# A change to a kernel

A Trainium2 kernel in raw Bass. Each change is traced through the code before it is run; then its result is given, and at the end why.

## The inputs

From the reference program:

~~~python
D_MODEL = 1024
BATCH = 1
SEQ = 512
DEPTH = 1
POOL_WINDOWS = (2, 4, 8, 16)
POOL_GROUPS = len(POOL_WINDOWS)
POOL_GROUP_W = 128
POOL_W = POOL_GROUPS * POOL_GROUP_W
N_HEADS = 8
HEAD_DIM = 64
N_KV_GROUPS = 2
HEADS_PER_GROUP = N_HEADS // N_KV_GROUPS
ATTN_W = N_HEADS * HEAD_DIM
KV_W = N_KV_GROUPS * HEAD_DIM
N_KV_SLOTS = 6
N_NSA_BRANCHES = 3
CMP_BLOCK = 32
CMP_STRIDE = 16
CMP_HIDDEN = 128
SEL_BLOCK = 64
N_SELECT = 16
WINDOW = 512
QUERY_CHUNK = 16
ROPE_THETA = 500000.0
ROT_DIM = HEAD_DIM // 4
N_MERGE = 2
D_FF = 2816
CONV_WIDTH = 3
IN_W = POOL_W + ATTN_W + N_KV_SLOTS * KV_W + N_HEADS * N_NSA_BRANCHES + N_MERGE * D_MODEL
RMS_EPS = 1e-6
NEG_INF = -1e30
SEL_FORCE = 1e9
DEPTH_2 = 2
CHUNK = 64
Q_BLOCK = 128
EPS = 1e-6
GLA_HEADS = 4
GLA_DK = 64
GLA_DV = 128
GLA_RANK = 16
GLA_TAU = 16.0
DSA_HEADS = 4
DSA_HD = 128
IDX_HEADS = 8
IDX_HD = 64
TOPK_MAX = 256
DIFF_HEADS = 4
DIFF_HD = 64
BR_W = 512
N_BRANCH = 3
N_IN = int(sum(SIZES))
F32 = jnp.float32
def setup_inputs(seed=0):
    out = dict(first_inputs(seed))
    for name, value in second_inputs(seed + 1).items():
        if name != "x":
            out[name + "_2"] = value
    return out
def setup_inputs(seed=0):
    import zlib
    import numpy as np
    out = dict(_drawn_inputs(seed))
    spreads = {}
    factors = {'q_norm_g': 8.0,
     'k_norm_g': 8.0,
     'conv_b': 8.0,
     'norm_g_2': 2.858,
     'gla_ba_2': 2.958,
     'gla_norm_g_2': 7.579,
     'dsa_qn_g_2': 8.0,
     'dsa_kn_g_2': 8.0,
     'diff_qn_g_2': 8.0,
     'diff_kn_g_2': 8.0,
     'diff_lq1_2': 3.294,
     'diff_lk1_2': 8.0,
     'diff_lk2_2': 8.0}
    for name, (base, spread) in spreads.items():
        noise = np.random.default_rng([zlib.crc32(name.encode()), seed]).standard_normal(out[name].shape)
        drawn = base * np.exp(spread * noise) if base else spread * noise
        out[name] = jnp.asarray(drawn.astype(out[name].dtype))
    for name, factor in factors.items():
        out[name] = (out[name] * factor).astype(out[name].dtype)
    return out
~~~

## The kernel

This version passes the check below. Parts that the changes do not touch are left out, as marked.

~~~python
from contextlib import ExitStack
import numpy as np
import concourse.bass as bass
from concourse import mybir
F32 = mybir.dt.float32
F32R = mybir.dt.float32r
BF16 = mybir.dt.bfloat16
I32 = mybir.dt.int32
ALU = mybir.AluOpType
ACT = mybir.ActivationFunctionType
AX = mybir.AxisListType
P = 128
S = 512
D = 1024
KT = D // P
QT = S // P
# ... lines 17 to 28 left out
LAYERS = 2
CHUNK = 2048
OFF = (0, 128, 384, 768)
STEP = 384
# ... lines 33 to 38 stand in the diff
V_QG, V_KG = 124, 125
V_PE = 128
V_GLA, V_DQ, V_DK, V_CQ, V_CK = 192, 194, 196, 198, 200
V_LAM = 202
V_ROPE = 210
NVEC = 274
# ... lines 45 to 50 left out
NCST = 506
M_ID, M_TRI, M_CH, M_CMP = 0, 128, 256, 384
NMSK = 512
# ... lines 54 to 66 left out
def positions(sections):
    at, c, t = {}, 0, 0
    for name, n, per in sections:
        at[name] = (c, n, t, per)
        c += n
        t += n * per
    return at, c, t
# ... lines 74 to 86 left out
def two_block_kernel(nc, x_in, pos_in, w_in, vec_in, cst_in, msk_in, cmpw_in, small_in, out):
    with ExitStack() as ctx:
        def sb(name, shape, dt):
            return ctx.enter_context(nc.sbuf_tensor(name, shape, dt))
        def sem(name):
            return ctx.enter_context(nc.semaphore(name))
# ... lines 93 to 97 left out
        work = sb("work", [P, 15360], F32)
        vec, cst, msk = sb("vec", [P, NVEC], F32), sb("cst", [P, NCST], F32), sb("msk", [P, NMSK], BF16)
# ... lines 100 to 103 left out
        ps = [ctx.enter_context(nc.psum_tensor(f"ps{i}", [P, S], F32)) for i in range(2)]
        pt = [ctx.enter_context(nc.psum_tensor(f"pt{i}", [P, S], F32)) for i in range(2)]
        po = [ctx.enter_context(nc.psum_tensor(f"po{i}", [P, S], F32)) for i in range(2)]
        def wv(at, *dims):
            n = int(np.prod(dims))
            v = work[:, at:at + n]
# ... lines 110 to 127 left out
        idb = msk[:, M_ID:M_ID + P]
# ... lines 129 to 149 left out
        sc_ready, mx_ready, ex_done = sem("sc_ready"), sem("mx_ready"), sem("ex_done")
# ... lines 151 to 178 left out
        p_ready, x_back, yp_lo, kcd_ready = sem("p_ready"), sem("x_back"), sem("yp_lo"), sem("kcd_ready")
# ... lines 180 to 305 left out
        def act_tiles(act, name, l, evacuate, only=None):
# ... lines 307 to 324 left out
        def dve_next(dve, name, l, after=None):
# ... lines 326 to 345 left out
        def swap_tile(n):
            name, l, at = (("cmp", None, 1), ("up0", None, 3), ("iq", 0, 3), ("iq", 1, 3))[n]
# ... lines 348 to 420 left out
        def act_root(act, n):
            act.wait_ge(ss_done, n + 1)
            nc.scalar.activation(stat[:, 40:44], ps[0][:, 0:QT], ACT.Sqrt, scale=1.0 / D,
                                 bias=con(C_EPS)).then_inc(root_ready, 1)
# ... lines 425 to 461 left out
        pnmx = [nst[:, 64 + 8 * x:72 + 8 * x] for x in range(2)]
        psum_ = [nst[:, 80 + 8 * x:88 + 8 * x] for x in range(2)]
# ... lines 464 to 492 left out
        qr = [[rv(5120 + 1024 * b + 512 * y, 512) for y in range(2)] for b in range(2)]
        kr = [[rv(7168 + 1024 * b + 512 * y, 512) for y in range(2)] for b in range(2)]
# ... lines 495 to 512 left out
        p2_f = [wv(13568 + 512 * b, S) for b in range(2)]
# ... lines 514 to 531 left out
        def attn(s):
            return wv(10240 + EVEN * (s % 2), EVEN)
        def turned_attn(s, kb):
            p = attn(s)[:, P * kb + STEP * kb:]
            return bass.AP(p.tensor, p.offset, [p.ap[0], [STEP, QT - kb], [1, P]])
        def low_no(v):
            l = (v - U1) // 8
            return 4 * (U1 + 4 * l + v - U1 - 8 * l)
# ... lines 540 to 543 left out
        def pe_scores(pe, u, i, q, k, rows, mask):
            w = P * (i + 1)
            if 4 * u + i >= 2:
                pe.wait_ge(ex_done, 4 * u + i - 1)
            bank = ps[i % 2]
            three(bank[:, 0:w], [x[rows, i * P:i * P + P] for x in q], [x[rows, 0:w] for x in k], True, False)
            at, mk = mask(i)
            nc.tensor.matmul(bank[:, at:w], idb, mk, start=False, stop=True).then_inc(sc_ready, 1)
        def dve_max(dve, u, i):
            dve.wait_ge(sc_ready, 4 * u + i + 1)
            nc.vector.tensor_reduce(nmx[u % 2][:, i:i + 1], ps[i % 2][:, 0:P * (i + 1)], AX.X, ALU.max,
                                    negate=True).then_inc(mx_ready, 1)
        def act_exp(act, u, i, dst):
            w = P * (i + 1)
            act.wait_ge(mx_ready, 4 * u + i + 1)
            nc.scalar.activation(dst[:, OFF[i]:OFF[i] + w], ps[i % 2][:, 0:w], ACT.Exp, bias=nmx[u % 2][:, i:i + 1],
                                 accum_out=rsum[u % 2][:, i:i + 1]).then_inc(ex_done, 1)
        def make_diag(diag, factor):
            return nc.vector.tensor_tensor(diag, ident.unsqueeze(1).broadcast_to([P, QT, P]),
# ... lines 563 to 593 stand in the diff
            cols = slice(2 * i0, 2 * i1)
            nc.vector.reciprocal(prcp[:, cols], psum_[s % 2][:, cols])
            dve.drain()
            gate = g_f[:, i0:i1, 3 * t + 1 + b:3 * t + 14 + b:12]
            r = prcp[:, cols].rearrange("p (i g) -> p i g", g=2)
            nc.vector.tensor_tensor(r, r, gate, ALU.mult)
            dve.drain()
            for i in range(i0, i1):
                for g in range(2):
                    piece = p_buf(s, g)[:, OFF[i]:OFF[i] + P * (i + 1)]
                    last = nc.vector.tensor_scalar(piece, piece, prcp[:, 2 * i + g:2 * i + g + 1], None, ALU.mult)
            return last
        def turned(s, g, kb, i):
            return p_buf(s, g)[:, OFF[i] + kb * P:OFF[i] + kb * P + P]
        def pe_turn_pair(pe, s, kb):
            if kb == 0:
                pe.wait_ge(p_ready, s + 1)
            n = 8 * s + 2 * kb
            for g in range(2):
                if n >= 2:
                    pe.wait_ge((pt_hi, pt_lo)[g], n)
                for i in range(kb, QT):
                    last = nc.tensor.transpose(pt[g][:, (i - kb) * P:(i - kb + 1) * P],
                                               p_buf(s, g)[:, OFF[i] + kb * P:OFF[i] + kb * P + P], ident)
# ... lines 618 to 628 left out
        def pe_pv_pair(pe, s, kb):
            t, b, w = s // 2, s % 2, S - P * kb
            if kb == 0 and b == 0:
                if t == 0:
                    pe.wait_ge(kcd_ready, 2)
                    pe.wait_ge(vn_in, 2)
                else:
                    pe.wait_ge(o_out, 2 * t)
            pe.wait_ge(pt_hi, 8 * s + 2 * kb + 2)
            pe.wait_ge(pt_lo, 8 * s + 2 * kb + 2)
            for i in range(kb, QT):
                for g in range(2):
                    at = P * b + 64 * g
                    last = nc.tensor.matmul(po[g][y_rows(g), i * P:i * P + P], v32[:, kb, at:at + 64], turned(s, g, kb, i),
                                            start=(b + kb + i == 0), stop=False)
                    if kb == QT - 1:
                        last.then_inc(pv_done, 1)
            if kb == QT - 1 and b == 1:
                if t == 0:
                    pe.wait_ge(ct_out, 2)
                for g in range(2):
                    rows = slice(32 * t, 32 * t + 32)
                    nc.tensor.matmul(po[g][y_rows(g), :], vc_f[rows, 64 * g:64 * g + 64], ct_f[g][rows, :], start=False,
                                     stop=True).then_inc(o_done, 1)
# ... lines 653 to 674 left out
        def copy_to(dst, func=ACT.Copy, **kw):
# ... lines 676 to 718 left out
        def act_out(act, name, l, dst, norm):
            c0, _, t0, _ = section(name, l)
            par0, slot0 = par_of(name, l)
            for n in range(KT):
                if n < 7:
                    act.wait_ge(mm_done, t0 + n + 1)
                    nc.scalar.activation(dst[:, n, :], pp[(par0 + n) % 2][:, :], ACT.Copy).then_inc(evac, 1)
# ... lines 726 to 752 left out
        U1 = 16
        PAIRS = 8
# ... lines 755 to 776 left out
        def act_tm_tile(act, name, l, n, dst, func=ACT.Copy, convert=True):
# ... lines 778 to 783 left out
            nc.scalar.activation(dst, src, func).then_inc(evac, 1)
# ... lines 785 to 809 left out
        def act_wide(act, name, l, i, dst, func=ACT.Copy):
# ... lines 811 to 814 left out
            nc.scalar.activation(dst, src, func).then_inc(evac, 1)
# ... lines 816 to 833 left out
        def act_t(act, n, dst, bank, gain):
            act.wait_ge(t_done, n + 1)
            nc.scalar.activation(dst, bank[:, :], ACT.Copy, scale=gain).then_inc(t_hi, 1)
# ... lines 837 to 840 left out
        def pe_turn(pe, v, kb, src):
            if kb == 0:
                pe.wait_ge(p_ready, v - U1 + PAIRS + 1)
            pe.wait_ge(pt_lo, low_no(v) + kb - 1)
            for i in range(kb, QT):
                last = nc.tensor.transpose(pt[kb % 2][:, (i - kb) * P:(i - kb + 1) * P],
                                           src[:, OFF[i] + kb * P:OFF[i] + kb * P + P], ident)
            last.then_inc(tr_done, 1)
        def pe_turn_attn(pe, v, s, kb):
            if kb == 0:
                pe.wait_ge(p_ready, v - U1 + PAIRS + 1)
            pe.wait_ge(pt_hi, 4 * v + kb - 1)
            for i in range(kb, QT):
                last = nc.tensor.transpose(pt[kb % 2][:, (i - kb) * P:(i - kb + 1) * P],
                                           attn(s)[:, STEP * i + kb * P:STEP * i + kb * P + P], ident)
# ... lines 856 to 860 left out
        def pe_pv_tm(pe, v, s, kb, bank):
            pe.wait_ge(pt_hi, 4 * v + kb + 1)
            for i in range(kb, QT):
                last = nc.tensor.matmul(bank[:, i * P:i * P + P], attn(s)[:, STEP * i + kb * P:STEP * i + kb * P + P],
# ... lines 865 to 867 left out
        def dot_bank(p, g):
            return (ps, pt)[p % 2][g]
        def pe_dots(pe, l, p):
# ... lines 871 to 876 left out
            for x, y in ((0, 0), (0, 1), (1, 0)):
                for g in range(2):
                    rows = y_rows(g)
                    last = nc.tensor.matmul(dot_bank(p, g)[:, 0:w], iqr[x][rows, hp, i * P:i * P + P], ikr[y][rows, 0:w],
# ... lines 881 to 904 left out
        def dve_topk(dve, i):
# ... lines 906 to 912 left out
                dve.drain()
                nc.vector.match_replace(sc, m8, sc, TAKEN)
            dve.drain()
# ... lines 916 to 947 stand in the diff
            nc.vector.scalar_tensor_tensor(out=c[:, 1:2], in0=c[:, 0:1], scalar=nlam[:, l:l + 1],
                                           in1=sums[:, 2 * i:2 * i + 1], op0=ALU.mult, op1=ALU.mult)
            dve.drain()
            p1 = attn(s)[:, STEP * i:STEP * i + w]
            last = nc.vector.scalar_tensor_tensor(out=p1, in0=p2_f[i % 2][:, 0:w], scalar=c[:, 1:2], in1=p1, op0=ALU.mult,
                                                  op1=ALU.add)
            if i == QT - 1:
                last.then_inc(p_ready, 1)
                nc.vector.reciprocal(r1[s % 2], sums.rearrange("p (i g) -> p i g", g=2)[:, :, 0])
        def dve_scale_row(dve, u, s, i):
            w = P * (i + 1)
            dve.wait_ge(ex_done, 4 * u + i + 1)
# ... lines 960 to 962 left out
            piece = p_of(P_DSA, s % 2)[:, OFF[i]:OFF[i] + w]
            last = nc.vector.tensor_scalar(piece, piece, r, None, ALU.mult)
            if i == QT - 1:
                last.then_inc(p_ready, 1)
        def dve_sums(dve, base, parts, sq, ss):
            for h in range(4):
                dve.wait_ge(ln_sq, base + h + 1)
                last = nc.vector.tensor_reduce(ss[:, parts * 4 * h:parts * 4 * h + 4 * parts],
                                               sq(h).rearrange("p (a d) -> p a d", a=4 * parts), AX.X, ALU.add)
# ... lines 972 to 981 left out
        D_BANKS = (po[0], po[1], ps[0], ps[1])
        def pe_layer(pe, l):
# ... lines 984 to 1006 left out
            tb, v0, u0 = T_LAYER * l, U1 + 8 * l, U1 + 12 * l
# ... lines 1008 to 1012 left out
            for s in range(4 + 1):
                if s < 4:
                    pe.wait_ge(t_lo, tb + 2 * s + 2)
                for i in range(QT):
                    if s < 4:
                        if s == 0 and i >= 1:
                            pe.wait_ge(sel_ready, 3 * l + i)
                        pe_scores(pe, u0 + s, i, qr[s % 2], kr[s % 2], slice(0, P), selected)
# ... lines 1021 to 1048 left out
            pe_t(pe, ps[0], cq_tm[:, 0, :])
            pe_t(pe, ps[1], ck_tm[:, 0, :])
            for p in range(6, 8):
                pe_wide(pe, "cz", l, p)
            for s in range(4 + 1):
                if s < 4:
# ... lines 1055 to 1061 stand in the diff
                    if s >= 2 and i == 0:
                        pe_pv_tm(pe, v0 + s - 2, s - 2, 3, po[s % 2])
                    if s >= 1 and i >= 1:
                        if i == 1:
# ... lines 1066 to 1112 left out
            for c in range(8 + 1):
                for past in (c - 2, c - 1) if c >= 2 and c % 2 == 0 else ():
# ... lines 1115 to 1118 left out
                    for hd in range(4):
                        rows, at = y_rows(hd % 2), P * (hd // 2)
                        bank = D_BANKS[2 * (past % 2) + hd % 2]
                        last = nc.tensor.matmul(bank[:, at:at + P], gq_f[rows, hd // 2, P * i:P * i + P],
                                                st_f[past % 2][rows, hd // 2, :],
                                                start=True, stop=True)
                    last.then_inc(gla_o, 1)
                if c < 8:
                    i = c // 2
                    if c % 2 == 0:
                        for hd in range(4):
                            for b in range(2):
                                rows = y_rows(b)
                                last = nc.tensor.matmul(pt[b][y_rows(hd % 2), P * (hd // 2):P * (hd // 2) + P],
                                                        kd_f[rows, i, 64 * hd:64 * hd + 64],
                                                        gv_f[rows, i, P * hd:P * hd + P], start=True, stop=True)
# ... lines 1135 to 1147 left out
        def act_layer(act, l):
# ... lines 1149 to 1196 left out
            nc.scalar.activation(ln_root[:, 0:32], ln_ss[:, 0:32], ACT.Sqrt, scale=1.0 / P,
                                 bias=con(C_EPS)).then_inc(ln_rt, 1)
            act_tiles(act, "bgate", l, copy_to(merged, ACT.Sigmoid))
            tb, v0, u0 = T_LAYER * l, U1 + 8 * l, U1 + 12 * l
            c0, _, t0, _ = section("bz", l)
            par0, slot0 = par_of("bz", l)
            for n in range(4):
                if n == 3:
                    act_t(act, tb, qr[0][0], po[0], col(V_DQ + l))
                    act_t(act, tb + 1, kr[0][0], po[1], col(V_DK + l))
# ... lines 1207 to 1210 left out
            for s in range(4 + 1):
                for i in range(QT):
# ... lines 1213 to 1220 left out
                    if s < 3 and i == 1:
                        act_t(act, tb + 2 * s + 2, qr[(s + 1) % 2][0], po[s % 2], col(V_DQ + l))
                    if s < 3 and i == 2:
                        act_t(act, tb + 2 * s + 3, kr[(s + 1) % 2][0], po[s % 2], col(V_DK + l))
# ... lines 1225 to 1247 left out
            nc.scalar.activation(ln_root, ln_ss, ACT.Sqrt, scale=1.0 / 64, bias=con(C_EPS)).then_inc(ln_rt, 1)
# ... lines 1249 to 1252 left out
            act_t(act, tb, qr[0][0], ps[0], col(V_CQ + l))
            act_t(act, tb + 1, kr[0][0], ps[1], col(V_CK + l))
# ... lines 1255 to 1257 left out
            par0, slot0 = par_of("cgate", l)
            for s in range(4 + 1):
                for i in range(QT):
# ... lines 1261 to 1267 stand in the diff
                        act_turned_attn(act, v0 + s - 1, s - 1, i)
                    if s < 3 and i == 1:
                        act_t(act, tb + 2 * s + 2, qr[(s + 1) % 2][0], po[s % 2], col(V_CQ + l))
                    if s < 3 and i == 2:
                        act_t(act, tb + 2 * s + 3, kr[(s + 1) % 2][0], po[s % 2], col(V_CK + l))
# ... lines 1273 to 1283 left out
            nc.scalar.activation(ln_root[:, 0:16], ln_ss[:, 0:16], ACT.Sqrt, scale=1.0 / P,
                                 bias=con(C_EPS)).then_inc(ln_rt, 1)
# ... lines 1286 to 1300 left out
            nc.scalar.activation(za, za, ACT.Exp, scale=-1.0)
            act.drain()
            nc.scalar.activation(za, za, ACT.Ln, bias=con(C_ONES1)).then_inc(g_exp, 1)
            act_tiles(act, "gq", l, copy_to(gq_f, scale=0.125))
            act.wait_ge(suf_done, l + 1)
            for x in range(2):
                nc.scalar.activation(za_f[:, 2 * x:2 * x + 2, :].rearrange("p a b -> p (a b)"), pt[x][:, :], ACT.Exp)
            nc.scalar.activation(dec_f, po[0][:, 0:16].rearrange("p (a b) -> p a b", a=2), ACT.Exp)
            act.drain().then_inc(decayed, 1)
            act_branch(act, "cbr", l, POST_BR(l, 1), br2_f)
            for c in range(8 + 1):
# ... lines 1312 to 1315 left out
                for past in (c - 2, c - 1) if c >= 2 and c % 2 == 0 else ():
                    i, rows = past // 2, y_rows(past % 2)
                    act.wait_ge(gla_o, 8 * l + past + 1)
                    for g in range(2):
                        bank = D_BANKS[2 * (past % 2) + g]
                        dst = a_f[rows, i, :].rearrange("p (h g d) -> p h g d", h=2, g=2)[:, :, g, :]
                        last = nc.scalar.activation(dst, bank[rows, 0:256].rearrange("p (h d) -> p h d", h=2), ACT.Copy)
# ... lines 1323 to 1329 left out
            nc.scalar.activation(ln_root[:, 0:16], ln_ss[:, 0:16], ACT.Sqrt, scale=1.0 / P,
                                 bias=con(C_EPS)).then_inc(ln_rt, 1)
# ... lines 1332 to 1377 left out
        def dve_layer(dve, l):
# ... lines 1379 to 1392 left out
            nc.vector.tensor_tensor(ik_f, ik_f, ps[1][:, :], ALU.mult).then_inc(ik_scaled, 1)
# ... lines 1394 to 1422 left out
            tb, v0, u0 = T_LAYER * l, U1 + 8 * l, U1 + 12 * l
            dve_t(dve, tb, qr[0], po[0], col(V_DQ + l))
            dve_t(dve, tb + 1, kr[0], po[1], col(V_DK + l))
            c0, slot0 = section("cq", l)[0], par_of("cq", l)[1]
            for s in range(4 + 1):
                for i in range(QT):
# ... lines 1429 to 1438 left out
                    if s < 3 and i == 1:
                        dve_t(dve, tb + 2 * s + 2, qr[(s + 1) % 2], po[s % 2], col(V_DQ + l))
                    if s < 3 and i == 2:
                        dve_t(dve, tb + 2 * s + 3, kr[(s + 1) % 2], po[s % 2], col(V_DK + l))
# ... lines 1443 to 1451 left out
            def key_sums(j):
                if j < 4:
                    dve.wait_ge(ln_sq, 16 * l + 12 + j + 1)
                    nc.vector.tensor_reduce(ln_ss[:, 32 + 8 * j:40 + 8 * j], sq_c(4 + j).rearrange("p (a d) -> p a d", a=8),
                                            AX.X, ALU.add)
# ... lines 1457 to 1467 left out
            tb, v0 = tb + 8, v0 + 4
            dve_t(dve, tb, qr[0], ps[0], col(V_CQ + l))
            dve_t(dve, tb + 1, kr[0], ps[1], col(V_CK + l))
# ... lines 1471 to 1484 stand in the diff
                        dve_t(dve, tb + 2 * s + 2, qr[(s + 1) % 2], po[s % 2], col(V_CQ + l))
                    if s < 3 and i == 2:
                        dve_t(dve, tb + 2 * s + 3, kr[(s + 1) % 2], po[s % 2], col(V_CK + l))
# ... lines 1488 to 1567 left out
        def dve_y_dsa(dve, l, s):
            dve.wait_ge(pv_done, U1 + 8 * l + s + 1)
            nc.vector.tensor_tensor(z_b[:, s, :], po[s % 2][:, :], z_b[:, s, :], ALU.mult).then_inc(y_ready, 1)
        def dve_o_diff(dve, l, s):
            dve.wait_ge(pv_done, U1 + 8 * l + 4 + s + 1)
# ... lines 1573 to 1634 left out
        def _(pe):
# ... lines 1636 to 1661 left out
            for x in range(16):
                for kv in range(2):
                    last = nc.tensor.matmul(ps[kv][hid_rows(kv), 0:P], blk_f[kv][:, x, :], w1_f[:, 16 * kv + x, :],
# ... lines 1665 to 1688 left out
            for t in range(4):
                bank = (pt[0], pt[1], ps[0], ps[1])[t]
# ... lines 1691 to 1714 left out
            pe.wait_ge(kcd_ready, 1)
            pe.wait_ge(q_out, 4)
            for i in range(QT):
# ... lines 1718 to 1721 left out
                seen = msk[:, M_CMP + 32 * i:M_CMP + 32 * i + 32].unsqueeze(1).broadcast_to([P, 8, 32])
                last = nc.tensor.matmul(bank, idb, seen, start=False, stop=(i % 2 == 1))
# ... lines 1724 to 1731 left out
            for s in range(PAIRS + 1):
                if s < PAIRS and s % 2 == 0:
                    pe.wait_ge(ring_in, s // 2 + 1)
                for i in range(QT):
                    if s == PAIRS - 2 and i >= 1:
                        pe.wait_ge(pool_out, i)
# ... lines 1738 to 1747 stand in the diff
                        pe_turn_pair(pe, s - 1, i)
                    if s < PAIRS:
                        pe_tile_part(pe, "mg", None, 2 * s + i // 2, 2 * (i % 2) + 1, 4)
                    else:
                        pe_branch(pe, "merge1", None, lambda k: yp, lambda k, x: pe.wait_ge(yp_lo, 4), [0], [i])
                    if s == PAIRS - 2:
# ... lines 1754 to 1771 stand in the diff
                  late=(MW_X[0:4], MW_X[4:8]))
            for j in range(4):
                pe_raw(pe, 1, "up0", None, j, j)
# ... lines 1775 to 1781 left out
        def _(act):
# ... lines 1783 to 1827 left out
            nc.scalar.activation(lam[:, 4:8], pt[1][:, 0:4], ACT.Exp).then_inc(lam_exp, 1)
# ... lines 1829 to 1837 left out
            for kv in range(2):
                act.wait_ge(hid_done, kv + 1)
                nc.scalar.activation(hid_s[hid_rows(kv), :], ps[kv][hid_rows(kv), 0:P], ACT.Silu).then_inc(hid_silu, 1)
            act.dma_start(poolw, small_in[:, 0:4 * P].rearrange("p (g n) -> p g n", g=4)).then_inc(poolw_in, 16)
            act.wait_ge(tm_summed, 4)
            nc.scalar.activation(hroot[:, 0:32], hss[:, 0:32], ACT.Sqrt, scale=1.0 / 64,
                                 bias=con(C_EPS)).then_inc(tm_root, 1)
# ... lines 1845 to 1864 left out
            nc.scalar.activation(hroot[:, 32:50], hss[:, 32:50], ACT.Sqrt, scale=1.0 / 64,
                                 bias=con(C_EPS)).then_inc(tm_root, 1)
            c0, _, t0, _ = section("vsw")
            par0, slot0 = par_of("vsw", None)
            for n in range(4):
                act_tm_tile(act, "vsw", None, n, v_f[:, n, :])
                if n == 1:
                    for t in range(4):
                        act.wait_ge(tq_done, t + 1)
                        nc.scalar.activation(q_f[:, t, :], (pt[0], pt[1], ps[0], ps[1])[t][:, :], ACT.Copy,
                                             scale=col(V_QG)).then_inc(q_out, 1)
            for b in range(2):
                act.wait_ge(tk_done, b + 1)
                nc.scalar.activation(kr[b][0], po[b][:, :], ACT.Copy, scale=col(V_KG + 1 + b)).then_inc(tk_hi, 1)
# ... lines 1879 to 1882 left out
            last.then_inc(kcd_ready, 1)
# ... lines 1884 to 1886 left out
            nc.scalar.activation(g_f.rearrange("p a b -> p (a b)"), po[0][:, 0:96], ACT.Sigmoid).then_inc(kcd_ready, 1)
            cp = cp_f.rearrange("p i g m -> p (i g m)")
            for x in range(2):
                act.wait_ge(cs_sub, x + 1)
                nc.scalar.activation(cp[:, 512 * x:512 * x + 512], cp[:, 512 * x:512 * x + 512],
                                     ACT.Exp).then_inc(cs_exp, 1)
# ... lines 1893 to 1899 left out
                nc.scalar.activation(br_f[:, tt % 2, :], bank[:, :], ACT.Copy).then_inc(evac, 1)
            for s in range(PAIRS + 1):
                for i in range(QT):
# ... lines 1903 to 1909 stand in the diff
                        for x in range(2, 4):
                            nc.scalar.activation(yp[0][:, x, :], u_f[:, x, :], ACT.Copy).then_inc(yp_hi, 1)
                    if s < PAIRS and i % 2 == 1 and (s, i) != (PAIRS - 1, 3) or s == PAIRS and i == 0:
                        m = 2 * s + i // 2 if s < PAIRS else 15
                        act.wait_ge(mm_done, t0 + m + 1)
                        if m == 15:
                            act.wait_ge(pv_done, 2 * PAIRS - 2)
# ... lines 1917 to 1919 left out
                    if s == PAIRS - 2:
                        act.wait_ge(pool_mm, i + 1)
                        nc.scalar.activation(u_f[:, i, :], ps[i % 2][:, :], ACT.Copy, scale=col(V_PSCALE + i)
                                             ).then_inc(pool_out, 1)
                    if s == PAIRS and i == 0:
                        nc.scalar.activation(wv(4096, 4 * S), wv(4096, 4 * S), ACT.Sigmoid)
                    if s == PAIRS and i >= 1:
                        merge1_tile(i - 1)
                    if s == PAIRS and i == 2:
                        act_next(act, "mg", None, c0 + 7, (slot0 + 7) % 2)
                if s < PAIRS - 1:
# ... lines 1931 to 1945 left out
            for k in range(1, n):
                for m in range(4):
                    tt = 4 * k + m
                    if tt in (4, 6):
                        at = 6144 if tt == 4 else 7424
                        nc.scalar.activation(wv(at, 2 * S), wv(at, 2 * S), ACT.Sigmoid)
# ... lines 1952 to 2045 left out
        def dve_window(dve, g, w, span=1, end=None):
            at = 6 if g < 2 else 4
            src, bufs = u_f[:, g, :], [xT[:, at, :], xT[:, at + 1, :]]
            cur = {1: src, 4: bufs[1], 16: bufs[1]}[span]
            while span < (w if end is None else end):
                dst = bufs[0] if cur is not bufs[0] else bufs[1]
# ... lines 2052 to 2064 left out
        def _(dve):
# ... lines 2066 to 2134 left out
            for x in range(4):
                lo_g, hi_g = col(V_ROPE + ROT * x, 8), col(V_ROPE + ROT * x + 8, 8)
                for y, (table, gain) in enumerate(((cos_t, lo_g), (sin_t, hi_g), (cos_t, hi_g), (sin_t, lo_g))):
                    if x == 0 or x >= 2:
                        dst = rope_t[(0, 3, 1, 2)[x]][y]
                    else:
                        dst = rope_t[3][y]
                    if x == 1:
                        nc.vector.tensor_tensor(dst, table[:, 4, :], gain, ALU.mult)
                    else:
                        nc.vector.tensor_tensor(dst, table[:, 0:4, :], gain.unsqueeze(1).broadcast_to([P, 4, 8]),
# ... lines 2146 to 2155 left out
            for i in range(QT):
                dve.wait_ge(tm_squared, i + 1)
                nc.vector.tensor_reduce(hss[:, 8 * i:8 * i + 8], tm_sq[i % 2].rearrange("p (h d) -> p h d", d=64), AX.X,
# ... lines 2159 to 2171 left out
            for x in range(2):
                dve.wait_ge(tm_squared, 5 + x)
                nc.vector.tensor_reduce(hss[:, 32 + 8 * x:40 + 8 * x], tm_sq[x].rearrange("p (h d) -> p h d", d=64), AX.X,
                                        ALU.add).then_inc(tm_summed, 1)
            dve.wait_ge(tm_squared, 7)
            nc.vector.tensor_reduce(hss[0:N_CMP, 48:50], kc_sq[0:N_CMP, :].rearrange("p (h d) -> p h d", d=64), AX.X,
# ... lines 2178 to 2193 left out
            for b in range(2):
                dve.wait_ge(tk_hi, b + 1)
                nc.vector.scalar_tensor_tensor(out=kr[b][1], in0=po[b][:, :], scalar=col(V_KG + 1 + b),
                                               in1=kr[b][0].bitcast(F32), op0=ALU.mult,
                                               op1=ALU.subtract).then_inc(kr_ready, 1)
            cp = wv(T, 32, 32)
            for x in range(2):
# ... lines 2201 to 2203 left out
                nc.vector.tensor_reduce(mx, c3, AX.X, ALU.max)
# ... lines 2205 to 2208 left out
            c0, n, t0, per = section("mg")
            _, slot0 = par_of("mg", None)
            for s in range(PAIRS + 1):
                for i in range(QT):
# ... lines 2213 to 2223 stand in the diff
                            dve_conv(dve, c0 + s + 1, (slot0 + s - 1) % 2)
                    if s == 0 and i == 1:
                        dve_cmp_scale(dve, cp)
                    if s == 1 and i == 1:
# ... lines 2228 to 2231 left out
                        dve_window(dve, 3, 16, 1, 4)
                    if s == 2 and i == 3:
                        dve_window(dve, 3, 16, 4, 16)
                    if s == 3 and i == 1:
# ... lines 2236 to 2242 stand in the diff
                        dve.wait_ge(yp_hi, x - 1)
                        nc.vector.tensor_tensor(yp[1][:, x, :], u_f[:, x, :], yp[0][:, x, :].bitcast(F32),
                                                ALU.subtract).then_inc(yp_lo, 1)
            dve_conv(dve, c0 + 9, (slot0 + 9) % 2)
# ... lines 2247 to 2260 left out
            for r in range(3):
# ... lines 2262 to 2267 left out
                for k in range(ROUNDS[r]):
                    if r == 0 and k < 2:
                        dve.wait_ge(evac, t0 + 2 * k + 2)
                        for raw in (gp_f, vl_f):
                            nc.vector.tensor_tensor(raw[:, k, :], raw[:, k, :], ps[1][:, :], ALU.mult)
# ... lines 2273 to 2301 left out
        def _(pool):
# ... lines 2303 to 2309 left out
            nc.gpsimd.tensor_copy(msk[:, :], wv(T + 2048, NMSK)).then_inc(msk_done, 1)
            pool.wait_ge(evac, section("vsw")[2] + 4)
            pool.wait_ge(q_out, 1)
            split_pool(pool, qr[0], q_f[:, 0, :]).then_inc(ring_in, 1)
            pool.wait_ge(tm_fin, 4)
            nc.gpsimd.tensor_copy(v32, v_f).then_inc(vn_in, 2)
            def q_parts(t):
                if t >= 2:
                    pool.wait_ge(ex_done, 16 * (t - 1))
                pool.wait_ge(q_out, t + 1)
                split_pool(pool, qr[t % 2], q_f[:, t, :]).then_inc(ring_in, 1)
            for t in range(1, 4):
                q_parts(t)
            pool.wait_ge(ex_done, 8 * (PAIRS - 1))
# ... lines 2324 to 2371 left out
def _stream(a):
# ... lines 2373 to 2381 left out
    def rows(m):
# ... lines 2383 to 2487 left out
def kernel(**inputs):
# ... lines 2489 to 2491 left out
    cst, msk = _constants()
# ... lines 2493 to 2517 left out
~~~

## The check

Each version is built for the chip and then run in the instruction-level simulator with its race detector on. The run must end, and the outputs must be finite and agree with the reference within bounds. A version can fail by a data race, a semaphore race, a deadlock, NaN or inf, wrong values, a read of memory that it has not written, or a refusal by the build. The simulator fills memory that was never written with NaN and refuses most reads of bytes that still belong to an earlier tile.

## Change 1, to the kernel above

~~~diff
--- before.py
+++ after.py
@@ -33,6 +33,7 @@
 EVEN = 13 * P
 TRI = 1280
 KOFF = (0, 512, 896, 1152)
+SC_AT = (0, 128, 0, 0)
 V_MIX, V_FFN, V_N2 = 0, 8, 16
 V_CONVB, V_CONVW = 32, 54
 V_PSCALE = 120
@@ -563,31 +564,43 @@
                                            factor.unsqueeze(2).broadcast_to([P, QT, P]), ALU.mult)
         def p_buf(s, g):
             return wv(P1 + TRI * (2 * (s % 2) + g), TRI)
+        def rows_in(s, u):
+            return ((0, 1), (), (2,), (3,))[u] if s == 0 else ((0, 1), (2,), (3,), ())[u]
         def pe_score_pair(pe, s, i):
-            t, b, w, n = s // 2, s % 2, P * (i + 1), 8 * s + 2 * i
-            if n >= 2:
+            t, b, w, n, at = s // 2, s % 2, P * (i + 1), 8 * s + 2 * i, SC_AT[i]
+            if n >= 2 and i != 1:
                 pe.wait_ge(ex_done, n)
             for x, y in ((0, 0), (0, 1), (1, 0)):
                 for g in range(2):
                     rows = y_rows(g)
-                    nc.tensor.matmul(ps[g][:, 0:w], qr[t % 2][x][rows, i * P:i * P + P], kr[b][y][rows, 0:w],
-                                     start=(x + y == 0), stop=False)
+                    nc.tensor.matmul(ps[g][:, at:at + w], qr[t % 2][x][rows, i * P:i * P + P], kr[b][y][rows, 0:w],
+                                     start=(x + y == 0 and i != 1), stop=False)
+        def pe_mask_pair(rows, at_mask):
             for g in range(2):
-                nc.tensor.matmul(ps[g][:, i * P:w], idb, msk[:, M_TRI:M_TRI + P], start=False,
-                                 stop=True).then_inc(sc_ready, 1)
-        def dve_max_pair(dve, s, i):
+                for i in rows:
+                    at = SC_AT[i] + i * P
+                    last = nc.tensor.matmul(ps[g][:, at:at + P], idb, msk[:, at_mask:at_mask + P], start=False,
+                                            stop=(i == rows[-1]))
+                last.then_inc(sc_ready, len(rows))
+        def bank_no(i, g):
+            return 2 * g + 2 if i < 2 else 2 * i + g + 1
+        def ex_no(i, g):
+            return 2 * g + i + 1 if i < 2 else 2 * i + g + 1
+        def dve_max_pair(dve, n, s, rows):
             for g in range(2):
-                dve.wait_ge(sc_ready, 8 * s + 2 * i + g + 1)
-                nc.vector.tensor_reduce(pnmx[s % 2][:, 2 * i + g:2 * i + g + 1], ps[g][:, 0:P * (i + 1)], AX.X, ALU.max,
-                                        negate=True).then_inc(mx_ready, 1)
-        def act_exp_pair(act, s, i):
-            w = P * (i + 1)
+                dve.wait_ge(sc_ready, n + bank_no(rows[0], g))
+                for i in rows:
+                    last = nc.vector.tensor_reduce(pnmx[s % 2][:, 2 * i + g:2 * i + g + 1],
+                                                   ps[g][:, SC_AT[i]:SC_AT[i] + P * (i + 1)], AX.X, ALU.max, negate=True)
+                last.then_inc(mx_ready, len(rows))
+        def act_exp_pair(act, s, rows):
             for g in range(2):
-                c = 2 * i + g
-                act.wait_ge(mx_ready, 8 * s + c + 1)
-                nc.scalar.activation(p_buf(s, g)[:, OFF[i]:OFF[i] + w], ps[g][:, 0:w], ACT.Exp,
-                                     bias=pnmx[s % 2][:, c:c + 1],
-                                     accum_out=psum_[s % 2][:, c:c + 1]).then_inc(ex_done, 1)
+                act.wait_ge(mx_ready, 8 * s + bank_no(rows[0], g))
+                for i in rows:
+                    w, c = P * (i + 1), 2 * i + g
+                    nc.scalar.activation(p_buf(s, g)[:, OFF[i]:OFF[i] + w], ps[g][:, SC_AT[i]:SC_AT[i] + w], ACT.Exp,
+                                         bias=pnmx[s % 2][:, c:c + 1],
+                                         accum_out=psum_[s % 2][:, c:c + 1]).then_inc(ex_done, 1)
         def dve_scale_pair(dve, s, i0, i1):
             t, b = s // 2, s % 2
             dve.wait_ge(ex_done, 8 * s + 2 * i1)
@@ -916,32 +929,26 @@
             nc.vector.tensor_scalar(selm[:, OFF[i]:OFF[i] + w], sc, TAKEN, NEG, ALU.is_gt,
                                     ALU.mult).then_inc(sel_ready, 1)
         def pe_score_diff(pe, l, s, i):
-            n, w = 4 * (U1 + 12 * l + 4) + 8 * s + 2 * i, P * (i + 1)
-            pe.wait_ge(ex_done, n)
+            n, w, at = 4 * (U1 + 12 * l + 4) + 8 * s + 2 * i, P * (i + 1), SC_AT[i]
+            if i != 1:
+                pe.wait_ge(ex_done, n)
             for x, y in ((0, 0), (0, 1), (1, 0)):
                 for g in range(2):
                     rows = y_rows(g)
-                    nc.tensor.matmul(ps[g][:, 0:w], qr[s % 2][x][rows, i * P:i * P + P], kr[s % 2][y][rows, 0:w],
-                                     start=(x + y == 0), stop=False)
+                    nc.tensor.matmul(ps[g][:, at:at + w], qr[s % 2][x][rows, i * P:i * P + P], kr[s % 2][y][rows, 0:w],
+                                     start=(x + y == 0 and i != 1), stop=False)
+        def act_exp_diff(act, l, s, rows):
+            n = 4 * (U1 + 12 * l + 4) + 8 * s
             for g in range(2):
-                nc.tensor.matmul(ps[g][:, i * P:w], idb, msk[:, M_CH:M_CH + P], start=False,
-                                 stop=True).then_inc(sc_ready, 1)
-        def dve_max_diff(dve, l, s, i):
-            n = 4 * (U1 + 12 * l + 4) + 8 * s + 2 * i
-            for g in range(2):
-                dve.wait_ge(sc_ready, n + g + 1)
-                nc.vector.tensor_reduce(pnmx[s % 2][:, 2 * i + g:2 * i + g + 1], ps[g][:, 0:P * (i + 1)], AX.X, ALU.max,
-                                        negate=True).then_inc(mx_ready, 1)
-        def act_exp_diff(act, l, s, i):
-            n, w = 4 * (U1 + 12 * l + 4) + 8 * s + 2 * i, P * (i + 1)
-            for g, dst in enumerate((attn(s)[:, STEP * i:STEP * i + w], p2_f[i % 2][:, 0:w])):
-                c = 2 * i + g
-                act.wait_ge(mx_ready, n + g + 1)
-                nc.scalar.activation(dst, ps[g][:, 0:w], ACT.Exp, bias=pnmx[s % 2][:, c:c + 1],
-                                     accum_out=psum_[s % 2][:, c:c + 1]).then_inc(ex_done, 1)
+                act.wait_ge(mx_ready, n + bank_no(rows[0], g))
+                for i in rows:
+                    w, c = P * (i + 1), 2 * i + g
+                    dst = p2_f[i % 2][:, 0:w] if g else attn(s)[:, STEP * i:STEP * i + w]
+                    nc.scalar.activation(dst, ps[g][:, SC_AT[i]:SC_AT[i] + w], ACT.Exp, bias=pnmx[s % 2][:, c:c + 1],
+                                         accum_out=psum_[s % 2][:, c:c + 1]).then_inc(ex_done, 1)
         def dve_combine(dve, l, s, i):
             w = P * (i + 1)
-            dve.wait_ge(ex_done, 4 * (U1 + 12 * l + 4) + 8 * s + 2 * i + 2)
+            dve.wait_ge(ex_done, 4 * (U1 + 12 * l + 4) + 8 * s + ex_no(i, 1))
             sums, c = psum_[s % 2], prcp[:, 2 * i:2 * i + 2]
             nc.vector.reciprocal(c[:, 0:1], sums[:, 2 * i + 1:2 * i + 2])
             dve.drain()
@@ -1055,7 +1062,10 @@
                     pe.wait_ge(t_lo, tb + 2 * s + 2)
                 for i in range(QT):
                     if s < 4:
-                        pe_score_diff(pe, l, s, i)
+                        for row in rows_in(s, i):
+                            pe_score_diff(pe, l, s, row)
+                        if rows_in(s, i):
+                            pe_mask_pair(rows_in(s, i), M_CH)
                         pe_tile_part(pe, "cgate", l, 2 * s + i // 2, 2 * (i % 2), 4)
                     else:
                         pe_tm_tile(pe, "gk", l, i, 0, 4)
@@ -1261,7 +1271,8 @@
                     if s < 4:
                         if i == 0 and s >= 2:
                             act.wait_ge(tr_done, 4 * (v0 + s - 2) + 4)
-                        act_exp_diff(act, l, s, i)
+                        if rows_in(s, i):
+                            act_exp_diff(act, l, s, rows_in(s, i))
                         if s == 0 and i == 0:
                             act_after_second(act, "cz", l)
                     if s >= 1:
@@ -1471,14 +1482,21 @@
             for s in range(4 + 1):
                 for i in range(QT):
                     if s < 4:
-                        dve_max_diff(dve, l, s, i)
+                        if i == 1:
+                            dve_combine(dve, l, s, 0)
+                        if rows_in(s, i):
+                            dve_max_pair(dve, 4 * (U1 + 12 * l + 4) + 8 * s, s, rows_in(s, i))
                         if s == 0 and i == 0:
                             cz = section("cz", l)[0] + 1
                             dve_conv(dve, cz + 2, cz % 2)
-                    if s < 4 and i >= 1:
-                        dve_combine(dve, l, s, i - 1)
-                    if s >= 1 and i == 0:
-                        dve_combine(dve, l, s - 1, 3)
+                        if i == 1:
+                            dve_combine(dve, l, s, 1)
+                        if i == (3 if s == 0 else 2):
+                            dve_combine(dve, l, s, 2)
+                        if s > 0 and i == 3:
+                            dve_combine(dve, l, s, 3)
+                    if s == 1 and i == 0:
+                        dve_combine(dve, l, 0, 3)
                     if s >= 2 and i == 0:
                         dve_o_diff(dve, l, s - 2)
                     if s < 3 and i == 1:
@@ -1738,10 +1756,11 @@
                     if s == PAIRS - 1 and i == 0:
                         pe.wait_ge(pool_out, 4)
                     if s < PAIRS:
-                        pe_score_pair(pe, s, i)
+                        for row in rows_in(s, i):
+                            pe_score_pair(pe, s, row)
+                        if rows_in(s, i):
+                            pe_mask_pair(rows_in(s, i), M_TRI)
                         pe_tile_part(pe, "mg", None, 2 * s + i // 2, 2 * (i % 2), 4)
-                    if s >= 2 and i == 0:
-                        pe_pv_pair(pe, s - 2, 3)
                     if s >= 1:
                         if s == 1 and i == 0:
                             pe.wait_ge(ct_out, 2)
@@ -1754,18 +1773,18 @@
                         pe.wait_ge(pool_in, i + 1)
                         if i == 0:
                             pe.wait_ge(poolw_in, 16)
-                        pe.wait_ge(ex_done, 8 * s + 2 * i + 2)
+                        pe.wait_ge(ex_done, 8 * s + min(2 * i + 4, 8))
                         nc.tensor.matmul(ps[i % 2][:, :], poolw[:, i, :], u_f[:, i, :], start=True,
                                          stop=True).then_inc(pool_mm, 1)
-                    if s >= 1 and i >= 1:
-                        pe_pv_pair(pe, s - 1, i - 1)
+                if s >= 1:
+                    for kb in range(QT):
+                        pe_pv_pair(pe, s - 1, kb)
                 if s == 0:
                     pe.wait_ge(cs_p, 1)
                     for g in range(2):
                         for i in range(QT):
                             last = nc.tensor.transpose(pt[g][:, i * P:i * P + P], cp_f[:, i, g, :], ident)
                         last.then_inc(ct_done, 1)
-            pe_pv_pair(pe, PAIRS - 1, 3)
             pe_branch(pe, "merge1", None, lambda k: yp if k < 2 else yn,
                       lambda k, x: pe.wait_ge(yp_lo if k < 2 else y_lo, x + 1), range(1, 4))
             pe_fm(pe, "wout", None, mw, KT, 256, lambda x: pe.wait_ge(m_lo, x - 3) if x >= 4 else pe.wait_ge(m_lo2, x + 1),
@@ -1903,7 +1922,8 @@
                     if s < PAIRS:
                         if i == 0 and s >= 2:
                             act.wait_ge(tr_done, 8 * (s - 2) + 8)
-                        act_exp_pair(act, s, i)
+                        if rows_in(s, i):
+                            act_exp_pair(act, s, rows_in(s, i))
                     if s >= 1:
                         act_pt_pair(act, s - 1, i)
                     if s == PAIRS - 1 and i == 3:
@@ -2213,11 +2233,16 @@
                     if s < PAIRS:
                         if i == 0 and s >= 2:
                             dve.wait_ge(ex_done, 8 * (s - 1))
-                        dve_max_pair(dve, s, i)
-                        if s == 0 and i == 1:
-                            dve.wait_ge(kcd_ready, 2)
-                        if i >= 1:
-                            dve_scale_pair(dve, s, i - 1, i)
+                        if rows_in(s, i):
+                            dve_max_pair(dve, 8 * s, s, rows_in(s, i))
+                        if i == 1:
+                            if s == 0:
+                                dve.wait_ge(kcd_ready, 2)
+                            dve_scale_pair(dve, s, 0, 2)
+                        if i == (3 if s == 0 else 2):
+                            dve_scale_pair(dve, s, 2, 3)
+                        if s > 0 and i == 3:
+                            dve_scale_pair(dve, s, 3, 4).then_inc(p_ready, 1)
                     if s >= 1:
                         dve_pt_pair(dve, s - 1, i)
                         if i == 0 and s < PAIRS:
@@ -2236,7 +2261,7 @@
                         dve_window(dve, 3, 16, 16)
                     if s == PAIRS and i >= 2:
                         gated_add(dve, section("merge1")[2], True, mg_f[i - 2], br_f, i - 2, i % 2, mg_f[i - 2])
-                if s < PAIRS:
+                if s == 0:
                     dve_scale_pair(dve, s, 3, 4).then_inc(p_ready, 1)
                 if s == PAIRS - 1:
                     for x in range(2, 4):
~~~

### Trace

1. Inventory, in diff order.
- `SC_AT = (0, 128, 0, 0)` gives each query row its first column in `ps[g]`.
- `rows_in` sets which rows are scored at which step; `pe_score_pair` scores at that column, with no wait and no `start` for row 1.
- `pe_mask_pair` adds masks and `sc_ready`; `bank_no` and `ex_no` are counts.
- `dve_max_pair` and `act_exp_pair` take row tuples (`pnmx`, `psum_`, `p_buf`, `mx_ready`, `ex_done`).
- `pe_score_diff`, `act_exp_diff` and `dve_combine` do the same for the second attention (`attn(s)`, `p2_f[i % 2]`).
- The loops of PE, ACT and DVE in the layer are re-ordered, with `dve_combine` calls moved.
- The pair loops are re-ordered: scale groups, the `ex_done` wait before the pool products, and all `pe_pv_pair(s-1, kb)` after the i loop.

2. PSUM layout of rows 0 and 1. Row 0 covers columns 0:128 and row 1 covers 128:384, inside 512. Masks land at 0:128 and 256:384; row 2's at 256:384 and row 3's at 384:512, each the last block of its row. Does row 1 overwrite stale data without `start`? Row 0's first matmul clears the written bits of the whole bank over all four quadrants and sets them only for 0:128. The PSUM page of the Trainium skill says a flagless matmul overwrites where the bit is clear, so row 1's first product overwrites and the next ones add. The layout is right.

3. Counts per s. `sc_ready`: rows (0,1) add 2 for g=0 and 2 for g=1, giving 2 and 4; `bank_no(0, g)` is 2, 4. Row 2 gives 5, 6 and row 3 gives 7, 8, as `2 * i + g + 1` says. `mx_ready` follows the same numbers. `ex_done` goes 1, 2 (g=0, rows 0 and 1), 3, 4 (g=1), 5, 6, 7, 8; `ex_no(0,1)` = 3 and `ex_no(1,1)` = 4. Eight per s, so later bases such as `4 * u + i - 1` still hold, with row 3 last in g order.

4. Is a bank shared by two engines at once? PE finishes the masks of `ps[0]` before `ps[1]`; DVE reads a bank only after its masks; ACT reads it only after both maxima, since the increment is on `last`. Row 0 of s waits `ex_done` 8s, row 2 waits 8s+4, row 3 waits 8s+6, each covering all earlier exps. Row 1 follows row 0 on the same queue before any mask signal. No overlap here.

5. Pool products at s=6. i=0 waits 48+4, i=1 waits 48+6, i=2 and i=3 wait 56. These match rows scored by then: (0,1), then 2, then 3. The next score waits `pool_out` i, and s=7 waits `pool_out` 4. Both counts can be reached, because ACT runs its exps before the pool copy of the same step.

6. Pair loop on DVE. s=0: maxima of rows 0,1 at i=0, scale (0,2) at i=1 waiting 4, maximum 2 then scale (2,3) waiting 6 at i=2? The line reads `i == (3 if s == 0 else 2)`, so for s=0 scale (2,3) comes at i=3 after maximum 3, and (3,4) after the loop with `p_ready` 1. For s=3: maximum 2 and scale (0,2) at i=1, maximum 3 and scale (2,3) at i=2, scale (3,4) at i=3 with `p_ready` 4. One `p_ready` per s. The gate slice `g_f[:, 0:2, ...]` has shape [P,2,2], matching `r`.

7. Are p buffers overwritten before `pe_pv_pair` reads them? ACT's exp of s reuses the slot of s-2. PE now runs all pv of s-2 at the end of trip s-1, before the scores of s, and the exp depends on those scores through `sc_ready` and `mx_ready`. Matmuls complete in program order, so the reads are done. `pt_hi` and `pt_lo` 8(s-1)+8 come from ACT and DVE step (s,3), which need turns and scores already issued. `o_done` now comes sooner and the `o_out` wait later, so no cycle shows. `pv_done` 14, for m=15, is met at the end of s=7. What writes during s=8 near `p_buf(7)` is partly left out.

8. Diff loop on DVE, with real order. s=0: i=0 maxima 0,1; i=1 combine 0, combine 1; i=2 maximum 2; i=3 maximum 3, combine 2. Then s=1, i=0: `dve_max_pair(... rows (0,1))`, and only afterwards `if s == 1 and i == 0: dve_combine(dve, l, 0, 3)`.

9. `p2_f` has two buffers, chosen by `i % 2`, with no s in the index. Within s=0: exp of row 2 writes `p2_f[0]` after maximum 2, which follows combine 0; exp of row 3 writes `p2_f[1]` after maximum 3, which follows combine 1. Both are ordered.

10. Who orders exp(s=1, row 1, g=1), writing `p2_f[1][:, 0:256]`, against combine(0, 3), reading `p2_f[1][:, 0:512]`? ACT's wait is `mx_ready, n + bank_no(0, 1)` = n+4. DVE raises that in the maxima of s=1, ahead of combine(0,3) on its queue. ACT's other wait at that step, `tr_done`, has the guard `s >= 2`. PE's row 0 of s=1 waits `ex_done` of s=0, which is ACT's own progress; turn (0,0), which needs `p_ready`, comes after the scores. No wait makes ACT follow combine(0,3). The removed order was maximum (1,0), combine (0,3), maximum (1,1), which did order it.

11. Could timing hide it? Combine(0,3) has a reciprocal, drains and two further operations behind the maxima, while ACT may start once the second increment arrives. A detector needs only the missing order. Row 0 of s=1 writes `p2_f[0]`, last read by combine(0,2), before the maxima: ordered.

12. Other trips: for s>0, combine 0 precedes maximum 2, combine 1 precedes maximum 3, and combine 3 at i=3 precedes the maxima of s+1. So only the s=0 to s=1 passage is open, once in each layer. `psum_` and `pnmx` alternate by s and are safe there.

13. Weighing. Counts, PSUM bits, pool products and pair buffers hold in the printed lines, and no deadlock was found. The one fault is ACT's write to `p2_f[1]` for s=1, row 1, unordered with DVE's read in combine(0,3), present on every schedule. The forecast is a data race in SBUF; wrong values would be its consequence.

Verdict before the run: it fails with a data race (chance of passing: 5 in 100).

### Result

The version failed with a data race.

~~~text
RaceCondition: Single-core race (core 0)
READ(work) without proper synchronization with prior op WRITE(work) which is Activation instruction #710, but this READ is only synchronized with Activation instructions through #704.
Prior Instruction I-11338 : ACT Activation out=[dt.float32@work_set+14080:[[15360, 128], [1, 256]], dt.float32@nst_set+91:[[240, 128], [1, 1]]] in=[dt.float32@ps1_set+128:[[512, 128], [1, 256]], dt.float32@nst_set+75:[[240, 128], [1, 1]], 1, 0] func=ActivationFunctionType.Exp  update:S[ex_done]++1
Current Instruction I-14587 : DVE TensorScalarPtr out=[dt.float32@work_set+11392:[[15360, 128], [1, 512]]] in=[dt.float32@work_set+14080:[[15360, 128], [1, 512]], dt.float32@nst_set+103:[[240, 128], [1, 1]], dt.float32@work_set+11392:[[15360, 128], [1, 512]]] op0=AluOpType.mult reverse0=False op1=AluOpType.add reverse1=False apply_transpose=False is_tensor_scalar_addr=False is_scalar_tensor_tensor=True is_tensor_tensor_scan=False negate_second_output=False  update:S[p_ready]++1
~~~

## Trying a fix

Step 10 found it. I-11338 is the exp of s=1, row 1, g=1, writing `p2_f[1]` at 14080 (13568+512); I-14587 is `dve_combine(dve, l, 0, 3)`, reading its 512 columns. The combine must precede the s=1 maxima, whose `mx_ready` increments release that exp.

~~~diff
--- before.py
+++ after.py
@@ -1483,4 +1483,6 @@
                 for i in range(QT):
                     if s < 4:
+                        if s == 1 and i == 0:
+                            dve_combine(dve, l, 0, 3)
                         if i == 1:
                             dve_combine(dve, l, s, 0)
@@ -1496,6 +1498,4 @@
                         if s > 0 and i == 3:
                             dve_combine(dve, l, s, 3)
-                    if s == 1 and i == 0:
-                        dve_combine(dve, l, 0, 3)
                     if s >= 2 and i == 0:
                         dve_o_diff(dve, l, s - 2)
~~~

The exp waits `mx_ready` at n+4, raised after the combine on the DVE queue, so its write follows the read. The combine waits for eight `ex_done` increments of s=0, none of which needs an s=1 maximum, so no cycle arises. Counts stay the same and `p_ready` comes earlier in the order. The remaining risk is a second fault, in a left-out line or in layer code that the run had not reached; it weighs moderately. Chance of passing: 84 in 100.

The patched version passed the check.

The pass confirms the new order for the simulator; the patched version was not run on a chip. The patch cures the fault: the moved call now precedes the maxima that release the exp, and the merged rows of the change stay. It gives up the chance for the s=1 exps of rows 0 and 1 to overlap that combine. A third `p2_f` buffer might keep the overlap, but no printed line shows free space for it.

## Why change 1 failed

The rule that decides is the message's: a read must be ordered with a write of the same bytes. `p2_f[i % 2]` is reused across s, so a signal that the next write waits for has to follow the last read. Before the change, combine (0, 3) stood between the maxima of rows 0 and 1 of s=1, and the exp of row 1 waited for the second of these.

A chip is exposed too: the Trainium skill's architecture page calls unsynchronised concurrent access to the same memory a real hazard. Here the exp could overwrite 256 columns before they are read.

The trace in hindsight. The forecast was right. Step 10 decided it; steps 8 and 9 supplied the order and the missing s in the index. Step 12 also held: it called the passage from s=0 to s=1 the only open one, and moving that one call was enough for the patched version to pass.

Recounted: `pv_done` 14 (two per s, s=0 to 6), the pool waits 52, 54, 56, 56, and `ex_no` 3 and 4 all hold.

The pass of the patched version settles the doubts about PSUM bits, pool waits, pair buffers and deadlock for the simulator only. Steps 7 and 10 rested partly on left-out lines: writers during s=8 and the rest of the ACT loop.

To carry over. When maxima for several rows are merged or moved ahead of a consumer, check each reused buffer, both within one s and across the step to the next: the last read must precede the increment that releases the next write, unless another wait orders the two. An index by row parity alone, as here, makes the step across s easy to miss.
